# A change to a kernel

A Trainium2 kernel in Tile. Each change is traced through the code before it is run; then its result is given, and at the end why.

## The inputs

From the reference program:

~~~python
D_MODEL = 1024
BATCH = 1
SEQ = 512
DEPTH = 1
N_HEADS = 8
HEAD_DIM = 64
D_ATT = N_HEADS * HEAD_DIM
IDX_HEADS = 8
IDX_DIM = 32
TOPK_MAX = 256
Q_BLOCK = 128
D_RNN = 1024
RNN_BLOCKS = 16
RNN_BW = D_RNN // RNN_BLOCKS
CONV_W = 4
LRU_C = 8.0
D_FF = 2816
EPS = 1e-6
SPLITS = (D_ATT, HEAD_DIM, HEAD_DIM, IDX_HEADS * IDX_DIM, IDX_DIM, IDX_HEADS,
          D_RNN, D_RNN, D_MODEL, D_MODEL)
N_IN = sum(SPLITS)
kernel_name = "hybrid_dsa_rglru_macaron"
_drawn_inputs = setup_inputs
def setup_inputs(seed: int = 0) -> dict:
    key = jax.random.key(seed)
    ks = jax.random.split(key, 24)
    f32 = jnp.float32
    def w(k, shape, fan_in):
        return jax.random.normal(k, shape, f32) * (fan_in ** -0.5)
    def gain(k, shape):
        return 1.0 + 0.01 * jax.random.normal(k, shape, f32)
    u = jax.random.uniform(ks[13], (DEPTH, D_RNN), f32, minval=0.9, maxval=0.999)
    a0 = u ** (1.0 / LRU_C)
    lam = jnp.log(a0) - jnp.log1p(-a0)
    return {
        "x": jax.random.normal(ks[0], (BATCH, SEQ, D_MODEL), f32),
        "ffn1_norm": gain(ks[1], (DEPTH, D_MODEL)),
        "ffn1_wg": w(ks[2], (DEPTH, D_MODEL, D_FF), D_MODEL),
        "ffn1_wu": w(ks[3], (DEPTH, D_MODEL, D_FF), D_MODEL),
        "ffn1_wd": w(ks[4], (DEPTH, D_FF, D_MODEL), D_FF),
        "mix_norm": gain(ks[5], (DEPTH, D_MODEL)),
        "w_in": w(ks[6], (DEPTH, D_MODEL, N_IN), D_MODEL),
        "conv_w": w(ks[7], (DEPTH, CONV_W, D_RNN), CONV_W),
        "conv_b": 0.01 * jax.random.normal(ks[8], (DEPTH, D_RNN), f32),
        "rg_wa": w(ks[9], (DEPTH, RNN_BLOCKS, RNN_BW, RNN_BW), RNN_BW),
        "rg_ba": 0.01 * jax.random.normal(ks[10], (DEPTH, D_RNN), f32),
        "rg_wx": w(ks[11], (DEPTH, RNN_BLOCKS, RNN_BW, RNN_BW), RNN_BW),
        "rg_bx": 0.01 * jax.random.normal(ks[12], (DEPTH, D_RNN), f32),
        "rg_lam": lam,
        "w_att_proj": w(ks[14], (DEPTH, D_ATT, D_MODEL), D_ATT),
        "w_rnn_proj": w(ks[15], (DEPTH, D_RNN, D_MODEL), D_RNN),
        "w_out": w(ks[16], (DEPTH, D_MODEL, D_MODEL), D_MODEL),
        "ffn2_norm": gain(ks[17], (DEPTH, D_MODEL)),
        "ffn2_wg": w(ks[18], (DEPTH, D_MODEL, D_FF), D_MODEL),
        "ffn2_wu": w(ks[19], (DEPTH, D_MODEL, D_FF), D_MODEL),
        "ffn2_wd": w(ks[20], (DEPTH, D_FF, D_MODEL), D_FF),
        "final_norm": gain(ks[21], (D_MODEL,)),
    }
def setup_inputs(seed=0):
    import zlib
    import numpy as np
    out = dict(_drawn_inputs(seed))
    spreads = {}
    factors = {'ffn1_norm': 8.0,
     'mix_norm': 7.183,
     'conv_b': 12.101,
     'rg_ba': 64.0,
     'rg_bx': 64.0,
     'ffn2_norm': 55.463,
     'final_norm': 30.109}
    for name, (base, spread) in spreads.items():
        noise = np.random.default_rng([zlib.crc32(name.encode()), seed]).standard_normal(out[name].shape)
        drawn = base * np.exp(spread * noise) if base else spread * noise
        out[name] = __import__('jax').numpy.asarray(drawn.astype(out[name].dtype))
    for name, factor in factors.items():
        out[name] = (out[name] * factor).astype(out[name].dtype)
    return out
~~~

## The kernel

This version passes the check below. Parts that the changes do not touch are left out, as marked.

~~~python
from contextlib import ExitStack
import numpy as np
import concourse.bass as bass
import concourse.tile as tile
from concourse import mybir
from concourse._compat import with_exitstack
from concourse.masks import make_identity
F32 = mybir.dt.float32
F32R = mybir.dt.float32r
AF = mybir.ActivationFunctionType
ALU = mybir.AluOpType
P = 128
S = 512
D = 1024
KD = D // P
DFF = 2816
KF = DFF // P
# ... lines 18 to 20 left out
QB = 128
NQ = S // QB
# ... lines 23 to 54 left out
V_G1, V_GM, V_G2, V_GF = 0, 8, 16, 24
# ... lines 56 to 64 left out
        self.ready, self.read, self.writer, self.table = {}, {}, {}, None
# ... lines 66 to 76 left out
    def add(self, which, cost, outs, ins):
        start = self.time[which]
        for i in ins:
            start = max(start, self.seen(i, which))
        for o in outs:
            start = max(start, self.ready.get(self.key(o), -1.0), self.read.get(self.key(o), -1.0))
        end = self.time[which] = start + cost
        for i in ins:
            self.read[self.key(i)] = max(end, self.read.get(self.key(i), 0.0))
        for o in outs:
            self.ready[self.key(o)], self.writer[self.key(o)] = end, which
# ... lines 88 to 96 left out
        self.ready[self.key(out)] = self.read[self.key(src)] = self.time["DMA"] + lag
# ... lines 98 to 110 left out
class Stage:
# ... lines 112 to 114 left out
    def add(self, name, engine, dur, needs, fn, lag=0.0, at=0.0):
        needs = [(n, 0.0) if type(n) is str else n for n in needs]
        self.ops[name] = dict(engine=engine, dur=dur, needs=needs, fn=fn, lag=lag, at=at)
    def run(self, free, chain):
# ... lines 119 to 132 left out
        while left:
# ... lines 134 to 149 left out
            for at, name in sorted(starts):
                e = ops[name]["engine"]
                late, since, held = best[e]
# ... lines 153 to 194 left out
    def dma_start(self, out, src, **kw):
        self.plan.copy(out, src, self.which)
        return self.engine.dma_start(out, src, **kw)
# ... lines 198 to 209 left out
def hybrid_kernel(ctx, tc, xt, xrow, vec, w1s, w1u, w1d, wm, wki, wrg, watt, wrnn, wout, w2u, w2d, gf, out):
    nc = tc.nc
    plan = Plan()
    V, A = plan.engine("DVE", nc.vector), plan.engine("ACT", nc.scalar)
    G, T = plan.engine("POOL", nc.gpsimd), plan.engine("PE", nc.tensor)
    Q = plan.engine("SP", nc.sync)
    const = ctx.enter_context(tc.tile_pool(name="const", bufs=1))
# ... lines 217 to 223 left out
    wsp = ctx.enter_context(tc.tile_pool(name="wsp", bufs=3))
    tmp = ctx.enter_context(tc.tile_pool(name="tmp", bufs=4))
    patt = ctx.enter_context(tc.tile_pool(name="patt", bufs=3))
    small = ctx.enter_context(tc.tile_pool(name="small", bufs=4))
# ... lines 228 to 231 left out
    WMAX = KD * P
    mixing, loans = [], []
    def nm(s):
        cnt[0] += 1
        return f"{s}_{cnt[0]}"
    def slot(dt=F32, name="s", last=False):
        if loans and last:
            return loans.pop()
        if mixing:
            plan.free("slot", SLOTS - 2 * COUPLES)
            held = plan.live["slot"]
            spare = [h for h in mixing if plan.key(h) not in held]
            if spare and dt is F32:
                return plan.take("slot", spare[-last])
        return plan.take("whole", plan.take("slot", big.tile([P, S], dt, tag="slot", name=nm(name))))
    def couple(dt=F32, name="c"):
        return plan.take("couple", couples.tile([P, WMAX], dt, tag="couple", name=nm(name)))
    def work(name="t", cols=S):
        return plan.take("tmp", tmp.tile([P, cols], F32, tag="tmp", name=nm(name)))
    def awork(name="a"):
        return patt.tile([P, S], F32, tag="att", name=nm(name))
    def psum(tag="mm"):
        return psp.tile([P, S], F32, tag=tag, name=nm(tag))
    def psaux():
        return psum("aux")
# ... lines 257 to 260 left out
    mean = const.tile([P, P], F32, name="mean")
    epst = const.tile([P, 1], F32, name="epst")
    acc = resid.tile([P, S], F32, name="acc")
    rstd = resid.tile([P, S], F32, name="rstd")
    def col(base, k):
        return vt[:, base + k:base + k + 1]
    def wtiles(cols):
        r = raw.tile([P, WMAX], F32, tag="raw", name=nm("wr"))[:, :cols]
        h = wsp.tile([P, WMAX], F32R, tag="wh", name=nm("wh"))[:, :cols]
        l = wsp.tile([P, WMAX], F32R, tag="wl", name=nm("wl"))[:, :cols]
# ... lines 271 to 274 left out
    def wload(src, cols):
        r, h, l = wtiles(cols)
        Q.dma_start(r, src)
        wsplit(r, h, l)
        return h, l
    def mm3(ps, w, c, y, start, stop):
        h, l = w
        yh, yl = y
        T.matmul(ps, h[:, c], yh, start=start, stop=False)
        T.matmul(ps, h[:, c], yl, start=False, stop=False)
        T.matmul(ps, l[:, c], yh, start=False, stop=stop)
    def gemm(ps, w, ys, ks, first=True, last=True, m=P, since=0, upto=None):
        n = len(ks)
        for i, k in list(enumerate(ks))[since:upto]:
# ... lines 289 to 292 left out
    def square(k, sq, E):
        if E is A:
# ... lines 295 to 304 left out
            plan.drop(sq)
    def norm_tile(k, g, sums=True):
        if sums:
            norm_sum(k)
        yh, yl = slot(F32R, "yh"), slot(F32R, "yl")
        A.activation(yh, x[k], AF.Copy, scale=col(g, k))
        V.scalar_tensor_tensor(yl, x[k], col(g, k), f(yh), op0=ALU.mult, op1=ALU.subtract)
# ... lines 312 to 339 stand in the diff
        yield waits("ACT", pb)
        A.activation(rstd[:, blocks[0] * QB:(blocks[-1] + 1) * QB], pb, AF.Copy)
    def norm_rest(steps):
        for _ in steps:
            pass
    lo, hi = slice(0, HS), slice(HS, S)
    def operand_steps(add, g, soon, free_when):
        moving.update((n, [None] * (KD // 2)) for n in ("n11", "b21", "t2", "t1", "r", "q", "n22"))
        held, pa, pb, pairs, taken = [], {}, {}, {}, []
        def place(name):
            if free_when() and not taken:
                taken.append(True)
                for k in ("pth", "ptl"):
                    t = ptp.tile([P, NQ * S], F32R, tag=k, name=nm("cm"))
                    held.extend(t[:, i * S:(i + 1) * S] for i in range(NQ))
            return held.pop(0) if held and (g != V_G2 or name in ("n11", "b21")) else slot(F32R, "cm")
# ... lines 356 to 364 left out
        def rounding(name, j, src, sign, both):
            def go():
                o = moving[name][j] = place(name)
                A.activation(o[:, lo], src(), AF.Copy, scale=sign)
                if both:
                    A.activation(o[:, hi], src(), AF.Copy, scale=-sign)
            return go
        def operand(name, j, src, needs, sign=1.0):
# ... lines 373 to 382 left out
            else:
                add(key, "POOL", 0.9, [key + "h"], lambda: G.dma_start(moving[name][j][:, hi], src(), accum_op=ALU.add), lag=5.5)
# ... lines 385 to 401 left out
    class Halves:
        def __init__(self, *tiles):
            self.tiles = tiles
        def __getitem__(self, key):
            rows_, c = key
            i, start = divmod(c.start or 0, S)
            return self.tiles[i][rows_, start:(c.stop or WMAX) - i * S]
    class Group:
        pass
    def group(wu, n, j, soon=False, first=True):
# ... lines 412 to 439 left out
        def sums(n=(0, 1)):
# ... lines 441 to 455 left out
    def ffn_up(y, wu, n0, hs, plain, g, waiting=(), given=(), ahead=None, begin=None, early=None, more=None):
# ... lines 457 to 461 left out
        raws, split_, sums, gates = list(given), [], [], []
# ... lines 463 to 469 left out
            h, l = (wsp.tile([P, WMAX], F32R, tag=t, name=nm(t)) for t in ("wh", "wl"))
# ... lines 471 to 488 left out
        units, spare = {}, halves_[KF - plain:]
# ... lines 490 to 501 left out
        at = {step: i for i, step in enumerate(stream)}
        def pair_tile(*ids):
            t = [wsp.tile([P, WMAX], F32R, tag=t, name=nm(t)) for t in ("wh", "wl")]
# ... lines 505 to 671 left out
        def all_products(times, at_, before, waiting, free_when):
# ... lines 673 to 678 left out
                split_.append(tuple(wsp.tile([P, WMAX], F32R, tag=t, name=nm(t)) for t in ("wh", "wl")))
# ... lines 680 to 686 left out
                add(f"wl{d}", "DVE", 1.14, [f"wh{d}"], lambda d=d: V.tensor_sub(split_[d][1], raws[d], f(split_[d][0])))
            for n, (pg, pu_) in enumerate(waiting):
# ... lines 689 to 705 left out
            for d, (n, j) in enumerate(direct):
# ... lines 707 to 712 left out
                if d or not times.get("begun"):
                    pe(f"D{d}.0", 2.72, [f"wl{d}"] + [f"{k}{m}" for k in "gu" for m in range(2) if waiting and n % 2], half(0))
# ... lines 715 to 748 left out
                add(f"wl.{i}", "DVE", 0.61, [f"wh.{i}"], lambda i=i, part=part: V.tensor_sub(part()[1], source(i), f(part()[0])))
# ... lines 750 to 779 left out
                add(f"l{o_}", "DVE", 0.62, [f"r{o_}"], lambda i=i, w=w: V.tensor_sub(units[i][1], ws[w].s2, f(units[i][0])))
# ... lines 781 to 835 left out
            for i in range(len(stream)):
                for n, parts_ in enumerate(ahead(i - len(stream))):
# ... lines 838 to 841 left out
                    for k, (engine, dur, fn, _) in enumerate(parts_):
                        name = f"T{i}.{n}.{k}"
# ... lines 844 to 850 left out
        def first_tiles():
# ... lines 852 to 854 left out
            norm = norm_steps(acc)
            h, l = (wsp.tile([P, WMAX], F32R, tag=t, name=nm(t)) for t in ("wh", "wl"))
# ... lines 857 to 870 left out
            all_products(dict(before=6.8, free=dict(PE=0.0, ACT=0.6, DVE=0.6, POOL=6.4)), dict(x=2.9, s=11.4), 1, waiting,
                         lambda: len(split_) > 3)
        def second_tiles():
            given_, (splits, groups) = early
            raws.extend(given_)
            ws.extend(groups)
            split_.extend(splits)
            norm = norm_steps(acc)
            sums.append(psum("aux"))
            gemm(sums[0], split_[0], y, range(KD), last=False, upto=KD // 2)
            for _ in range(3):
                next(norm)
            gemm(sums[0], split_[0], y, range(KD), first=False, last=False, since=KD // 2, upto=KD - 2)
            norm_rest(norm)
            gemm(sums[0], split_[0], y, range(KD), first=False, since=KD - 2)
            all_products(dict(begun=0.7, free=dict(PE=0.0, ACT=0.0, DVE=-0.5, POOL=0.0)), dict(x=-1.5, s=-1.5), 0, (),
# ... lines 887 to 896 left out
    def block_down(wd, plain, pairs, sums, made=None):
# ... lines 898 to 901 left out
            steps += run_(3, 6) + run_(7) + [(7, x_), (3, x_)] + run_(3, 6, None)
        else:
            steps += run_(3) + [(3, x_), (7, x_)] + run_(7)
        steps += [(4, x_), None] + run_(4)
        index = {s: i for i, s in enumerate(steps)}
        tasks = {}
        def task(i, *fs):
            tasks.setdefault(i, []).extend(fs)
        def blocks(b, n):
            return wd[b * (pairs // 2) + n]
        units, turned, ra, raws, s3 = {}, {}, {}, {}, {}
        def fetch(key, i):
            def load():
                raws[key] = raw.tile([P, WMAX], F32, tag="raw", name=nm("wr"))
                if type(i) is not int:
                    Q.dma_start(raws[key][:, :i.shape[-1]], i)
                    return
                late = not made and key in ((4, 0), (4, 1))
                (G if late else Q).dma_start(raws[key], wd[i])
            return [("SP", 0.6, load, False)]
        def unit(i, *srcs, n=None):
            n = n or WMAX // len(srcs)
            cols = n * len(srcs)
            def high():
                units[i // 2] = [wsp.tile([P, WMAX], F32R, tag=t, name=nm(t)) for t in ("wh", "wl")]
                for k, src in enumerate(srcs):
                    A.activation(units[i // 2][0][:, k * n:(k + 1) * n], src(), AF.Copy)
            def low():
                h, l = units[i // 2]
                for k, src in enumerate(srcs):
                    c = slice(k * n, (k + 1) * n)
                    V.tensor_sub(l[:, c], src(), f(h[:, c]))
            return [("ACT", 0.05 + 0.93 * cols / WMAX, high, True), ("DVE", 0.06 + 1.09 * cols / WMAX, low, True)]
# ... lines 935 to 937 left out
        def difference(n):
            ra[n] = two(slot(F32, "cr"))
            V.tensor_sub(ra[n], a(n, hi), b(n, hi))
        def reduced(n):
            if made:
                V.tensor_sub(a(n, hi), a(n, hi), a(n, lo))
            else:
                t = two(slot(F32, "cr"))
                A.activation(t, a(n, lo), AF.Copy, scale=-1.0)
                G.dma_start(a(n, hi), t, accum_op=ALU.add)
        SRC = {1: lambda n: a(n, lo), 5: lambda n: a(n, hi), 6: lambda n: a(n, lo), 3: lambda n: b(n, hi),
               7: lambda n: ra[n], 4: lambda n: a(n, lo), 2: lambda n: b(n, lo)}
        def operand(p, n):
            sign, made_ = -1.0 if p in (1, 3) else 1.0, []
            def high():
                made_.extend((slot(F32R, "ch"), slot(F32R, "cl")))
                for k in range(2):
                    c = (lo, hi)[k]
                    turned[p, 2 * n + k] = tuple(t[:, c] for t in made_)
                A.activation(two(made_[0]), SRC[p](n), AF.Copy, scale=sign)
# ... lines 958 to 967 left out
        def joined_base(n, k, row):
            if n == len(joined):
                joined.append(couple(F32, "sj"))
            Q.dma_start(joined[n][:, k * S:(k + 1) * S], rest(row))
        def joined_add(n, k, src):
            G.dma_start(joined[n][:, k * S:(k + 1) * S], src(), accum_op=ALU.add)
        if made:
            for at, n, k, row in ((-5, 0, 0, 2), (-4, 0, 1, 0), (-3, 1, 0, 2), (-2, 1, 1, 1)):
                task(at, [("SP", 0.6, lambda n=n, k=k, row=row: joined_base(n, k, row), False)])
            for at, n, k, src in ((1, 0, 0, lambda: rest(3)), (2, 1, 0, lambda: rest(0)), (10, 0, 1, lambda: joined[0][:, :S]),
                                  (20, 1, 1, lambda: joined[0][:, S:])):
                task(at, lambda n=n, k=k, src=src: joined_add(n, k, src))
        else:
            parts_ = {}
            def joined_load(row):
                parts_[row] = slot(F32, "sj")
                Q.dma_start(parts_[row], rest(row))
# ... lines 985 to 988 left out
            for at, row in ((-9, 0), (-8, 1), (3, 2), (5, 3)):
                task(at, [("SP", 0.6, lambda row=row: joined_load(row), False)])
            for at, o, m, n in ((20, "w5", 2, 3), (21, 2, 2, 0), (22, 0, 0, "w5"), (23, 1, 1, 0)):
                task(at, lambda o=o, m=m, n=n: joined_sum(o, m, n))
        used = []
        for i in range(0, len(steps), 2):
            st = steps[i]
            p, j = st
            if j == pairs:
                if not made:
                    srcs = [lambda k=k: parts_[k] for k in {1: (0, 1), 5: ("w5", 0), 3: (1, 2), 4: (3,)}[p]]
                    task(i - 4, unit(i, *srcs, n=S))
                    continue
                if p in (5, 7):
                    task(i - 4, unit(i, lambda n=(5, 7).index(p): joined[n]))
# ... lines 1004 to 1006 left out
                task(i - 4, unit(i, lambda key=key, c=src.shape[-1]: raws[key][:, :c], n=src.shape[-1]))
# ... lines 1008 to 1010 left out
            if p in (1, 4, 2):
                key = (p, n)
                used.append([i - 4, key, {1: 0, 2: 1, 4: 3}[p] * (pairs // 2) + n])
                srcs = [lambda key=key: raws[key]]
            elif made:
                key = (p, n)
                used.append([i - 4, key, made[p][n]])
                srcs = [lambda key=key: raws[key]]
            elif p == 7:
                srcs = [lambda n=n, k=k: s3[n][k] for k in range(2)]
            else:
                srcs = [lambda n=n: sums[n]]
            if p == 1:
                task(j, lambda n=n: difference(n))
            if p == 2:
                task(i, lambda n=n: reduced(n))
            if p == 5 and not made:
                def base(n=n):
                    sums.append(couple(F32, "sm"))
                    Q.dma_start(sums[n], blocks(2, n))
                def add(n=n):
                    G.dma_start(sums[n], blocks(3, n), accum_op=ALU.add)
                at = SUMS_AT[n]
                task(at, [("SP", 0.6, base, False)])
                task(at + 3, [("POOL", 1.2, add, False)])
            if p == 7 and not made:
# ... lines 1037 to 1047 stand in the diff
                task(index[5, j] - 3, second)
            if p == 3 and not made:
                def fourth(n=n):
                    G.dma_start(sums[n], blocks(1, n), accum_op=ALU.add)
                task(index[6, j] - 3, fourth)
            before = {1: 6, 6: 6, 7: i - index[5, j] - 1, 4: i - (index[7, j] if made else index[3, j] + 6)}.get(p, 5)
            if p == 6:
                task(i - before - 1, lambda n=n: V.tensor_sub(a(n, lo), b(n, hi), a(n, hi)))
            if p == 4:
                task(i - before - 1, lambda n=n: V.tensor_sub(a(n, lo), b(n, lo), a(n, lo)))
            task(i - before, operand(p, n))
            task(i - 4, unit(i, *srcs))
        used.sort(key=lambda u: u[0])
        for n, (first, key, i) in enumerate(used):
# ... lines 1062 to 1065 left out
            task(at, fetch(key, i))
        def parts_of(t):
            return t if type(t) is list else [("DVE", 0.4, t, False)]
        def tasks_at(i):
            for t in tasks.pop(i, ()):
                for _, _, fn, _ in parts_of(t):
                    fn()
        def take(i):
            return [parts_of(t) for t in tasks.pop(i, ())]
        d.take, d.task = take, task
        d.ends = [{st[0]: i for i, st in way if st} for way in (list(enumerate(steps))[::-1], enumerate(steps))]
        d.steps, d.index, d.tasks, d.tasks_at, d.units, d.turned = steps, index, tasks, tasks_at, units, turned
        return d
    def joined_operands(d, hs):
# ... lines 1080 to 1082 left out
            return [("DVE", 0.35, lambda: V.tensor_sub(o(), m(), n()), False)]
        def operand(p, src, sign=1.0):
            def high():
                t = slot(F32R, "cx")
                d.turned[p, joined_] = t[:, lo], t[:, hi]
                A.activation(t[:, lo], src(), AF.Copy, scale=sign)
                if sign > 0:
                    A.activation(t[:, hi], src(), AF.Copy, scale=-1.0)
            def low():
                h, l = d.turned[p, joined_]
                if sign > 0:
                    G.dma_start(l, src(), accum_op=ALU.add)
# ... lines 1095 to 1100 left out
        for n, parts_ in enumerate(turns_):
            d.task(JOINED_AT + n * JOINED_EVERY, parts_)
    ADDS = {1: [(0, 0, -1)], 5: [(1, 1, 1)], 6: [(1, 0, -1)], 3: [(1, 0, -1)], 7: [(1, 1, 1)], 2: [(0, 0, 1)], 4: [(0, 1, 1)]}
    CHAIN = {6: 1, 7: 1, 4: 1, 3: 5}
    V.memset(mean, 1.0 / D)
    V.memset(epst, EPS)
    make_identity(nc, ident)
    idle_ps, ones = psaux(), nc.const_aps.tensor(1.0, [P, P], F32)
# ... lines 1109 to 1112 left out
    firsts = [(raw.tile([P, WMAX], F32, tag="raw", name=nm("wr")), *(wsp.tile([P, WMAX], F32R, tag=t, name=nm(t)) for t in ("wh", "wl")))
              for _ in range(KD // 2 - 1)]
    firsts.append([couple(dt, "wf") for dt in (F32, F32R, F32R)])
    AH = [ptp.tile([P, NQ * S], F32, tag=k, name=nm("ahead")) for k in ("pth", "ptl")]
# ... lines 1117 to 1130 left out
        warm = small.tile([P, 1], F32, tag="st", name="warm")
# ... lines 1132 to 1161 left out
    sums = []
    d1 = block_down(w1d, PLAIN1, PAIRS1, sums)
# ... lines 1164 to 1167 left out
    def decay():
        zt = slot(F32, "zt")
        z, e, s_, s2 = (zt[:, 8 * i:8 * i + 8] for i in range(4))
        lam = vt[:, V_LAM:V_LAM + 8]
        A.activation(z, lam, AF.Abs)
        A.activation(e, z, AF.Exp, scale=-1.0)
        yield
        V.tensor_scalar(z, e, 2.0, None, op0=ALU.add)
        V.reciprocal(z, z)
        V.tensor_mul(s_, e, z)
        V.tensor_mul(s2, s_, s_)
# ... lines 1179 to 1183 left out
        V.scalar_tensor_tensor(cc, cc, 1.0, s_, op0=ALU.add, op1=ALU.mult)
        V.tensor_scalar(z, lam, -1.0, 0.0, op0=ALU.mult, op1=ALU.max)
        V.scalar_tensor_tensor(cc, cc, 2.0, z, op0=ALU.mult, op1=ALU.add)
        V.tensor_scalar(cc, cc, -8.0, None, op0=ALU.mult)
        V.tensor_scalar(hb, hb, 0.5, None, op0=ALU.mult)
# ... lines 1189 to 1195 left out
    for n, job in enumerate(jobs):
# ... lines 1197 to 1204 left out
    def mixer_fetch():
        if len(mixer_raws) < len(loads_):
            job = loads_[len(mixer_raws)]
            n, m = KD, columns(job)[1]
            r = raw.tile([P, WMAX], F32, tag="raw", name=nm("wr"))
            Q.dma_start(r[:, :n * m], kinds[job[0]](int(job[1:])))
            mixer_raws.append(r)
    def mixer_begin():
# ... lines 1213 to 1219 stand in the diff
                v = lambda t, w: t[:, :n * w].rearrange("p (k c) -> p k c", c=w)
                rv, hv = v(r, m), v(h, P)
                A.activation(hv[:, :, 0:m], rv, AF.Copy)
                A.activation(hv[:, :, m:64], rv[:, :, 0:64 - m], AF.Copy)
            mixer_begun.append((r, h, l))
    def mixer_prepare():
        if len(mixer_ws) < len(mixer_begun):
            n, m = KD, columns(loads_[len(mixer_ws)])[1]
            r, h, l = mixer_begun[len(mixer_ws)]
            if m == P:
                V.tensor_sub(l, r, f(h))
            else:
                v = lambda t, w: t[:, :n * w].rearrange("p (k c) -> p k c", c=w)
                rv, hv = v(r, m), v(h, P)
                V.tensor_sub(hv[:, :, 64:64 + m], rv, f(hv[:, :, 0:m]))
            mixer_ws.append((h, l))
    y, banks1 = [], {}
    steps, index, last = d1.steps, d1.index, len(d1.steps) - TAIL
    firsts1, lasts1 = d1.ends
    xr1, ssr, turned1 = [], const.tile([P, 2 * NQ], F32, name="ssr"), {}
# ... lines 1240 to 1243 left out
    def load_rows(s_, half):
        if not xr1:
            for t in ("pth", "ptl"):
                xr1.append(ptp.tile([P, NQ * S], F32, tag=t, name=nm("xr")).rearrange("p (m c) -> p m c", m=2))
        c = slice(half * S, (half + 1) * S)
        Q.dma_start(xr1[s_][:, :, c], xrow[s_ * HS:(s_ + 1) * HS, c].rearrange("(m p) c -> p m c", m=2))
    def chain1(p, m):
        key = CHAIN.get(p, p), m
        if key not in banks1:
            banks1[key] = psum("aux" if p == 2 else "mm")
        return banks1[key]
    def products1(i, ms=range(2)):
        if steps[i] is None:
            return
        h, l = (t[:, i % 2 * S:(i % 2 + 1) * S] for t in d1.units[i // 2])
        p, j = steps[i]
        sh, sl = d1.turned[p, j]
        starts = p in (1, 2, 5) and i == firsts1[p]
        opens = dict(skip_group_check=p not in (1, 2, 5))
        for m in ms:
            o, th, tl = chain1(p, m), sh[:, m * QB:(m + 1) * QB], sl[:, m * QB:(m + 1) * QB]
            T.matmul(o, th, h, start=starts, stop=False, **opens)
            T.matmul(o, tl, h, start=False, stop=False, **opens)
            T.matmul(o, th, l, start=False, stop=i == lasts1[p], **opens)
    def result1(p, m, s_, half, sign):
        r = rows1(2 * s_ + m, half)
        V.scalar_tensor_tensor(r, chain1(p, m), 0.5 * sign, r, op0=ALU.mult, op1=ALU.add)
    def results1(i):
        st = steps[i]
        if st and i == lasts1[st[0]]:
            for a in ADDS[st[0]]:
                for m in range(2):
                    result1(st[0], m, *a)
    def square_row(m, half):
        A.activation(work("sq"), rows1(m, half), AF.Square, accum_out=ssr[:, half * NQ + m:half * NQ + m + 1])
    def spread_row(m, half):
        u, turned1[m, half] = work("xp"), awork("xq")
        A.copy(bits(u).rearrange("p (k h t) -> p k h t", k=NQ, h=2), bits(rows1(m, half)).rearrange("p (k t h) -> p k h t", k=NQ, h=2))
        nc.sync.dma_start_transpose(bits(turned1[m, half]).rearrange("p (g r) -> p g r", r=QB), bits(u))
    def merge_row(m, half):
        src = bits(turned1.pop((m, half))).rearrange("p (k h r) -> p k r h", k=NQ, h=2)
        for i in range(2):
            to = bits(xs[2 * half + i]).rearrange("p (k r h) -> p k r h", k=2, h=2)
            A.copy(to[:, :, m * QB:(m + 1) * QB, :], src[:, 2 * i:2 * i + 2])
    def upper_half(k):
        y.append((slot(F32R, "yh"), slot(F32R, "yl")))
        A.activation(y[k][0][:, hi], x[k][:, hi], AF.Copy, scale=col(V_GM, k))
# ... lines 1291 to 1310 stand in the diff
        cs = decay()
        turn_ = lasts1[7]
        for i in range(last):
            if i in (turn_ - 1, turn_ + 1):
                for m in range(2):
                    for k in (0, 1) if i < turn_ else (0, 2):
                        products1(i + k, (m,))
            elif i not in (turn_, turn_ + 3):
# ... lines 1319 to 1324 left out
            if i > index[6, 0]:
                next(cs, None)
            for f_, args in late1.pop(i, ()):
                f_(*args)
        results1(last - 1)
        assert not late1
        for m in range(2):
# ... lines 1332 to 1340 stand in the diff
            ends.extend(aux() for _ in range(2))
        for k in range(NQ):
            T.transpose(ends[k // 2][:, (k % 2 * 2 + m) * QB:(k % 2 * 2 + m + 1) * QB], rows1(m, 1)[:, k * QB:(k + 1) * QB], ident)
        if not m:
            return
        for k in range(NQ):
            src, (h, l) = ends[k // 2][:, k % 2 * HS:(k % 2 + 1) * HS], y[NQ + k]
            A.activation(h[:, lo], src, AF.Copy, scale=col(V_GM, NQ + k))
            V.scalar_tensor_tensor(l[:, lo], src, col(V_GM, NQ + k), f(h[:, lo]), op0=ALU.mult, op1=ALU.subtract)
        for t, pt in zip(xs[2:], ends):
            A.activation(t.rearrange("p (k r) -> p k r", k=2)[:, :, :HS], pt.rearrange("p (k r) -> p k r", k=2), AF.Copy)
        plan.drop(*ends)
# ... lines 1353 to 1358 stand in the diff
        r, w = slot(F32, "gr")[:, :2 * P], slot(F32R, "gw")
        h, l = w[:, :2 * P], w[:, 2 * P:]
        G.dma_start(r, wrg[t])
        yield waits("ACT", r)
        A.activation(h, r, AF.Copy)
        yield waits("DVE", h)
        V.tensor_sub(l, r, f(h))
# ... lines 1366 to 1372 left out
    AM, ready = {}, set()
    def aux():
        return plan.take("aux", psaux())
# ... lines 1376 to 1379 left out
    def due(item, slack=None):
        if item[0] is None:
            return True
        which, tiles, na, nt, ns, key, nm, nw, late, nr = item[0]
        now = plan.time["PE"]
# ... lines 1385 to 1387 left out
        if key and key not in ready:
# ... lines 1389 to 1391 left out
        if nw > plan.free("tmp", 4) or nm > plan.free("mm", 4) or na > plan.free("aux", 4) or nt > plan.free("att", 3) or ns > plan.free("slot", SLOTS - 2 * COUPLES):
            return False
        if slack is not None and which != "PE" and plan.time[which] > now + slack * (1 + (which == "ACT") * AS):
            return False
        margin = EARLY if which != "PE" else -late
# ... lines 1397 to 1405 left out
    def masks():
        first = slot(F32, "am")
        G.memset(first[:, :QB], 0.0)
        G.affine_select(out=first[:, :QB], in_=first[:, :QB], pattern=[[-1, QB]], base=0,
                        channel_multiplier=1, compare_op=ALU.is_ge, fill=-NEG)
        yield waits("PE", KI, key="KI")
        steps = [(qb, h) for qb in range(1, NQ) for h in range(8)]
        ams, pls, rls = {}, {}, {}
        for n in range(len(steps) + 4):
            if n >= 4:
                qb, h = steps[n - 4]
                nk = (qb + 1) * QB
                rl = rls.pop((qb, h))
# ... lines 1419 to 1443 left out
            if n < len(steps):
                qb, h = steps[n]
                nk = (qb + 1) * QB
                yield waits("PE", QI[h], aux=1, key=h + 1)
# ... lines 1448 to 1452 left out
    def top_keys():
        for _ in range(1, NQ):
# ... lines 1455 to 1459 left out
            for r in range(TOPK // 8):
                m8 = small.tile([P, 8], F32, tag="m8", name=nm("m8"))
# ... lines 1462 to 1467 left out
    def head(qb, half, j, out, before):
# ... lines 1469 to 1475 left out
        yield waits("PE", QS[h], KL, aux=1)
# ... lines 1477 to 1481 left out
        st = small.tile([P, 4], F32, tag="st", name=nm("st"))
# ... lines 1483 to 1495 left out
        yield waits("ACT", st)
        A.activation(pm[:, :nk], pm[:, :nk], AF.Copy, scale=st[:, 2:3])
        yield waits("PE", pm, aux=1)
# ... lines 1499 to 1517 left out
        yield waits("PE", ptl, aux=1)
# ... lines 1519 to 1560 left out
    def second_weights():
        for pair in AT:
            plan.drop(*pair)
        t = [ptp.tile([P, NQ * S], F32, tag=k, name=nm("ahead")) for k in ("pth", "ptl")]
        raws = [q[:, i * WMAX:(i + 1) * WMAX] for q in t for i in range(2)]
        for i, r in enumerate(raws):
            Q.dma_start(r, w2u[i // 2, i % 2])
# ... lines 1568 to 1575 left out
        for i in (2, 3):
            h, l = couple(F32R, "wh"), couple(F32R, "wl")
            wsplit(raws[i], h, l)
# ... lines 1579 to 1586 left out
        early.extend((raws, (splits, [o for o, *_ in groups])))
        for r in raws[:2]:
            h, l = (wsp.tile([P, WMAX], F32R, tag=t, name=nm(t)) for t in ("wh", "wl"))
# ... lines 1590 to 1594 left out
    made = {p: [scratch.tile([P, WMAX + 16], F32, name=f"w{p}{n}")[:, :WMAX] for n in range(PAIRS2 // 2)] for p in (5, 7, 6, 3)}
    def sums_ahead():
# ... lines 1597 to 1600 left out
        for i in range(len(todo_) + 3):
# ... lines 1602 to 1605 left out
            if i >= 3:
                p, n = todo_[i - 3]
                nc.gpsimd.dma_start(made[p][n], second[p](n), accum_op=ALU.add)
# ... lines 1609 to 1611 left out
    def run_jobs():
# ... lines 1613 to 1615 left out
        for i, job in enumerate(jobs):
            ys, then = uses[job[0]](int(job[1:]))
            n, m = columns(job)
            load, at_ = place_[i]
# ... lines 1620 to 1623 left out
            for k in range(n):
                if i == 0 and k in (0, 2):
                    turn_rows(k // 2)
                if m == P:
                    mm3(ps, ws[load], slice(at_ + k * P, at_ + (k + 1) * P), ys[k], k == 0, k == n - 1)
                else:
                    if k:
                        T.matmul(ps[:m, :], ws[load][0][:, k * P:k * P + m], ys[k][1], start=False, stop=False)
# ... lines 1632 to 1638 stand in the diff
                    mixer_fetch()
                if k in (1, 5) and i > order[f"x{KD - 1}"] + 1 and not turning:
                    next(adding, None)
                if k == 5 and i >= len(jobs) - KD:
                    next(sooner, None)
                if k == n - 1:
                    if load != place_.get(i + 1, (None,))[0]:
# ... lines 1646 to 1652 left out
    wi = const.tile([P, NQ * 8], F32, name="wi")
# ... lines 1654 to 1659 left out
    def index_key(ps):
# ... lines 1661 to 1673 left out
        ready.add("KI")
    def index_query(t):
        def then(ps):
# ... lines 1677 to 1686 left out
            for j in range(4):
                q = QI[4 * t + j]
                for g, src in enumerate((qh, ql, qh, ql)):
                    yield waits("PE", src)
                    Q.dma_start(f(q[32 * g:32 * g + 32, :]), f(src[32 * j:32 * j + 32, :]))
                    yield waits("SP")
                ready.add(4 * t + j + 1)
# ... lines 1694 to 1700 stand in the diff
            if k < KD:
                yield waits("DVE", rstd, tmps=1)
                t = work("yf")
                V.scalar_tensor_tensor(t, x[k], col(V_GM, k), rstd, op0=ALU.mult, op1=ALU.mult)
                if k < COUPLES:
                    yield waits("ACT", t)
                    hl = couple(F32R, "yn")
# ... lines 1708 to 1713 left out
            if k:
                t, h, l = held.pop(0)
# ... lines 1716 to 1719 left out
    def key_value(ps):
        yield waits("DVE", ps, rstd, key="KI", tmps=1)
        kv, kw = work("kv"), joint.pop()
# ... lines 1723 to 1725 left out
        yield waits("PE", kw, aux=1, slots=3, rounded=3)
# ... lines 1727 to 1730 left out
        for b in range(NQ):
            T.transpose(pv[:, b * QB:(b + 1) * QB], kw[:, b * QB:(b + 1) * QB], ident)
# ... lines 1733 to 1737 left out
        blocks = pv.rearrange("p (b c) -> p b c", c=QB)
        pvv = blocks[:, :, 64:128]
# ... lines 1740 to 1743 left out
        V.tensor_scalar(wi.rearrange("p (b c) -> p b c", c=8), blocks[:, :, 32:40], 8 ** -0.5, 32 ** -0.5,
                        op0=ALU.mult, op1=ALU.mult)
        ready.add("wi")
# ... lines 1747 to 1749 left out
    def query(t):
        def then(ps):
# ... lines 1752 to 1754 left out
            for j in range(2):
                A.activation(QS[2 * t + j][o[j], :], ps[o[j], :], AF.Copy, scale=-1.0)
# ... lines 1757 to 1761 left out
            if t == 3:
# ... lines 1763 to 1765 left out
                ready.add("QS")
        return then
    def recurrent(t):
        def then(ps):
# ... lines 1770 to 1793 left out
            yield waits("PE", *xs, rgw[t][1], mm=2)
# ... lines 1795 to 1848 left out
        A.activation(small.tile([P, NQ], F32, tag="st", name=nm("warm"))[:, :1], epst, AF.Sigmoid)
# ... lines 1850 to 1899 left out
        V.scalar_tensor_tensor(m, m, 1.0, ps, op0=ALU.add, op1=ALU.mult)
# ... lines 1901 to 1908 left out
        V.scalar_tensor_tensor(sg, sg, 1.0, ps, op0=ALU.add, op1=ALU.mult)
# ... lines 1910 to 1925 left out
    def output(t):
        def then(ps):
# ... lines 1928 to 1931 left out
            if t < KEPT:
# ... lines 1933 to 1935 left out
                yield waits("PE", to)
# ... lines 1937 to 1952 left out
        for at in ATT:
# ... lines 1954 to 1989 left out
    steps, index, units, turned, tasks_at = d2.steps, d2.index, d2.units, d2.turned, d2.tasks_at
# ... lines 1991 to 2011 left out
        key = CHAIN.get(p, p), m
        if key not in banks:
# ... lines 2014 to 2028 left out
    def rows(m, half):
# ... lines 2030 to 2041 left out
        for half in range(2):
# ... lines 2043 to 2045 left out
    def squares(m, half, ss, E=A):
# ... lines 2047 to 2059 left out
    def norm_root(m):
        ss = norms[m]
        A.activation(ss[:, 3:4], ss[:, 2:3], AF.Sqrt, scale=1.0 / D, bias=ss[:, 1:2])
        rs = norms[m] = st_("rs", "m8")
# ... lines 2064 to 2067 left out
    def scaled(m, E=Q):
        rs, o = norms[m][:, 0:1], [slot(F32, "o") for _ in range(2)]
        A.activation(o[0], rows(m, 0), AF.Copy, scale=rs)
        E.dma_start(out[m * QB:(m + 1) * QB, :S], o[0])
        V.scalar_tensor_tensor(o[1], rows(m, 1), rs, gb[1], op0=ALU.mult, op1=ALU.mult)
        Q.dma_start(out[m * QB:(m + 1) * QB, S:], o[1])
    late, first7, last3 = {}, index[7, 0], lasts_[3]
    then = lambda i, f_, *a: late.setdefault(i, []).append((f_, a))
    for (m, half), at_ in MERGES.items():
# ... lines 2077 to 2087 left out
    with tc.manual_schedule(engines=ENGINES):
# ... lines 2089 to 2109 left out
        V.scalar_tensor_tensor(r, chain(4, 0), 0.5, r, op0=ALU.mult, op1=ALU.add)
# ... lines 2111 to 2114 left out
        V.scalar_tensor_tensor(r, chain(4, 1), 0.5, r, op0=ALU.mult, op1=ALU.add)
# ... lines 2116 to 2119 left out
        rs = norms[0][:, 0:1]
        A.activation(o0, rows(0, 0), AF.Copy, scale=rs)
# ... lines 2122 to 2124 left out
        V.tensor_scalar(o1, o1, rs, None, op0=ALU.mult)
        Q.dma_start(out[:QB, S:], o1)
        norm_root(1)
        o0, o1, rs, c = slot(F32, "o"), slot(F32, "o"), norms[1][:, 0:1], out[QB:2 * QB]
        A.activation(o0, rows(1, 0), AF.Copy, scale=rs)
# ... lines 2130 to 2138 left out
def _layout(i):
    def blocks(d, plain):
        pairs = KF - plain >> 1
        t = d[0].reshape(KF, P, 2, S)
        both = t[plain:].reshape(pairs // 2, 2, 2, P, 2, S).transpose(4, 2, 0, 3, 1, 5).reshape(2 * pairs, P, 2 * S)
        rest = t[:plain].reshape(plain // 2, 2, P, 2, S).transpose(3, 0, 2, 1, 4).reshape(plain, P, 2 * S)
        return np.concatenate([both, rest])
# ... lines 2146 to 2184 left out
~~~

## The check

Each version is built for the chip and then run in the instruction-level simulator with its race detector on. The run must end, and the outputs must be finite and agree with the reference within bounds. A version can fail by a data race, a semaphore race, a deadlock, NaN or inf, wrong values, a read of memory that it has not written, or a refusal by the build. The simulator fills memory that was never written with NaN and refuses most reads of bytes that still belong to an earlier tile. Tile gives a tile its slot at its first write; tiles of one tag take their slots in the order in which the code first writes them, while other ready work may be reordered; a deadlock over slots is found when the kernel is built.

## Change 1, to the kernel above

~~~diff
--- before.py
+++ after.py
@@ -312,28 +312,24 @@
         return yh, yl
     def waits(which, *tiles, aux=0, att=0, slots=0, key=None, mm=0, tmps=0, late=LATE, rounded=0):
         return which, tiles, aux, att, slots, key, mm, tmps, late, rounded
-    def norm_steps(*sums, blocks=range(NQ), total=None):
-        n = len(blocks)
+    def norm_steps(*sums, blocks=range(NQ)):
+        pc, n = psaux(), len(blocks)
+        for i, a in enumerate(sums):
+            if i:
+                yield waits("PE", a)
+            for j, b in enumerate(blocks):
+                T.matmul(pc[:, j * QB:(j + 1) * QB], a[:, b * QB:(b + 1) * QB], mean, start=i + j == 0,
+                         stop=i == len(sums) - 1 and j == n - 1)
+        yield waits("ACT", pc)
         sd = small.tile([P, NQ], F32, tag="st", name=nm("sd"))[:, :n]
-        if total is not None:
-            yield waits("DVE", total)
-            V.tensor_add(sd, total[:, :n], total[:, n:])
-            yield waits("ACT", sd)
-            A.activation(sd, sd, AF.Sqrt, scale=1.0 / D, bias=epst)
-        else:
-            pc = psaux()
-            for i, a in enumerate(sums):
-                if i:
-                    yield waits("PE", a)
-                for j, b in enumerate(blocks):
-                    T.matmul(pc[:, j * QB:(j + 1) * QB], a[:, b * QB:(b + 1) * QB], mean, start=i + j == 0,
-                             stop=i == len(sums) - 1 and j == n - 1)
-            yield waits("ACT", pc)
-            A.activation(sd, pc.rearrange("p (b c) -> p b c", c=QB)[:, :n, 0], AF.Sqrt, bias=epst)
+        A.activation(sd, pc.rearrange("p (b c) -> p b c", c=QB)[:, :n, 0], AF.Sqrt, bias=epst)
         yield waits("DVE", sd)
         rs = small.tile([P, NQ], F32, tag="m8", name=nm("rs"))[:, :n]
         V.reciprocal(rs, sd)
         yield waits("PE", rs, late=0.1)
+        yield from spread_root(rs, blocks)
+    def spread_root(rs, blocks):
+        n = len(blocks)
         pb = psaux()[:, :n * QB]
         for j in range(n):
             T.transpose(pb[:, j * QB:(j + 1) * QB], rs[:, j:j + 1].to_broadcast([P, P]), ident)
@@ -1037,11 +1033,17 @@
                 def base(n=n, k=0):
                     s3.setdefault(n, []).append(slot(F32, "s3"))
                     Q.dma_start(s3[n][k], blocks(2, n)[:, k * S:(k + 1) * S])
+                def other(n=n, k=0):
+                    s3[n].append(slot(F32, "s1"))
+                    Q.dma_start(s3[n][-1], blocks(0, n)[:, k * S:(k + 1) * S])
                 def add(n=n, k=0):
-                    G.dma_start(s3[n][k], blocks(0, n)[:, k * S:(k + 1) * S], accum_op=ALU.add)
-                for k in range(2):
-                    task(i + k - 14, lambda base=base, k=k: base(k=k))
-                    task(i + k - 12, lambda add=add, k=k: add(k=k))
+                    V.tensor_add(s3[n][k], s3[n][k], s3[n].pop(k + 1))
+                task(i - 14, base)
+                task(i - 13, other)
+                task(i - 6, add)
+                task(i - 12, lambda base=base: base(k=1))
+                task(i - 11, lambda other=other: other(k=1))
+                task(i - 5, lambda add=add: add(k=1))
             if p == 6 and not made:
                 def second(n=n):
                     G.dma_start(sums[n], blocks(0, n), accum_op=ALU.add)
@@ -1213,7 +1215,7 @@
         if len(mixer_begun) < len(loads_):
             n, m = KD, columns(loads_[len(mixer_begun)])[1]
             r = mixer_raws[len(mixer_begun)]
-            h, l = (wsp.tile([P, WMAX], F32R, tag=t, name=nm(t)) for t in ("wh", "wl"))
+            h, l = (wsp.tile([P, WMAX], F32R, tag=t, name=nm(t)) for t in ("wh", "wl")) if m == P else (couple(F32R, "wk"), None)
             if m == P:
                 A.activation(h, r, AF.Copy)
             else:
@@ -1291,20 +1293,21 @@
         V.scalar_tensor_tensor(y[k][1][:, hi], x[k][:, hi], col(V_GM, k), f(y[k][0][:, hi]), op0=ALU.mult, op1=ALU.subtract)
     late1 = {}
     then1 = lambda i, f_, *a: late1.setdefault(i, []).append((f_, a))
-    for i, (s_, half) in zip((1, 2, 8, 14), ((0, 0), (1, 1), (1, 0), (0, 1))):
+    for i, (s_, half) in zip((3, lasts1[1], lasts1[2], firsts1[7]), ((0, 0), (1, 1), (1, 0), (0, 1))):
         then1(i, load_rows, s_, half)
-    for p, s_, half, at in ((2, 0, 0, (2, 4, 8)), (3, 1, 0, (2, 4, 8)), (7, 1, 1, (1, 3, 7))):
+    for p, s_, half, at in ((2, 0, 0, (2, 4, 11)), (3, 1, 0, (2, 4, 10)), (7, 1, 1, (1, 3, 8))):
         for m in range(2):
             then1(lasts1[p] + at[0] + m, spread_row, 2 * s_ + m, half)
             then1(lasts1[p] + at[1] + m, square_row, 2 * s_ + m, half)
             then1(lasts1[p] + at[2] + m, merge_row, 2 * s_ + m, half)
     for k in range(KD // 2):
-        then1(lasts1[3] + 10 + k, lambda k=k: y.append(norm_tile(k, V_GM, False)))
-        then1(lasts1[7] + 8 + k // 2, upper_half, k + KD // 2)
+        then1(lasts1[7] + 2 + k, lambda k=k: y.append(norm_tile(k, V_GM, False)))
     for n in range(RAWS):
         then1(index[4, 3 + 2 * n] - 4, mixer_fetch)
-    then1(index[4, 4], mixer_begin)
-    then1(index[4, 4], mixer_prepare)
+    for j in (4, 6):
+        then1(index[4, j], mixer_begin)
+        then1(index[4, j], mixer_prepare)
+    then1(index[4, 6], lambda: A.activation(small.tile([P, 4], F32, tag="st", name=nm("root"))[:, :1], epst, AF.Sqrt))
     with tc.manual_schedule(engines=ENGINES):
         assert min(d1.tasks) >= 0
         plan.clear()
@@ -1332,9 +1335,15 @@
             for i in range(last, len(steps)):
                 products1(i, (m,))
             result1(4, m, *ADDS[4][0])
-            square_row(m, 1)
-        mixer_begin()
-        mixer_prepare()
+            if not m:
+                square_row(0, 1)
+                for k in range(KD // 2, KD):
+                    upper_half(k)
+        square_row(1, 1)
+        sd, rs1 = (small.tile([P, NQ], F32, tag=t, name=nm("rs")) for t in ("st", "m8"))
+        V.tensor_add(sd, ssr[:, :NQ], ssr[:, NQ:])
+        A.activation(sd, sd, AF.Sqrt, scale=1.0 / D, bias=epst)
+        V.reciprocal(rs1, sd)
     ends = []
     def turn_rows(m):
         if not ends:
@@ -1353,6 +1362,7 @@
         for t in ("pth", "ptl"):
             q = ptp.tile([P, NQ * S], F32R, tag=t, name=nm("QI"))
             QI.extend(q[:, j * S:(j + 1) * S] for j in range(4))
+        ready.add("rows")
     rgw, turning = {}, []
     def gate_weights(t):
         yield waits("PE", slots=2, rounded=1)
@@ -1632,7 +1642,7 @@
                     T.matmul(ps[:64 + m, :], ws[load][0][:, k * P:k * P + 64 + m], ys[k][0], start=k == 0, stop=k == n - 1)
                     if not k:
                         T.matmul(ps[:m, :], ws[load][0][:, k * P:k * P + m], ys[k][1], start=False, stop=False)
-                if k == 1 and not at_:
+                if k == 1 + (not i) and not at_:
                     mixer_begin()
                 if k == 3 and not at_:
                     mixer_prepare()
@@ -1694,7 +1704,8 @@
             plan.drop(qh, ql)
         return then
     def normalize():
-        yield from norm_steps(total=ssr)
+        yield waits("PE", rs1, key="rows", late=0.1)
+        yield from spread_root(rs1, range(NQ))
         ready.add("norm")
         held = []
         for k in range(KD + 1):
~~~

### Trace

1. The hunks in order.
 - `norm_steps` loses its `total` branch. Its tail becomes `spread_root` (tag "aux").
 - The `p == 7 and not made` block replaces an accumulating DMA with a second load `other` and a Vector add (list `s3[n]`, tag "slot").
 - `mixer_begin` takes a `couple` tile for narrow weights.
 - The `late1` times of row loads, spreads, squares, merges, `norm_tile`, `upper_half` and mixer steps move.
 - The end of the scheduled block computes `rs1`, and `upper_half` moves there.
 - `turn_rows` adds "rows" to `ready`.
 - One `k` condition in `run_jobs` changes.
 - `normalize` starts from `rs1`.

2. `norm_steps`. Do callers that step it by count still match? For one sum the yields are `waits("ACT", pc)`, `waits("DVE", sd)`, `waits("PE", rs, late=0.1)`, then the one on `pb`. The old else branch had the same four. `second_tiles` calls `next(norm)` three times, then `norm_rest(norm)`, so it lands in the same places. Closed by `yield from spread_root(rs, blocks)`, which carries the old tail and its own `n = len(blocks)`.

3. The `s3` hunk. The unchanged base is:
`s3.setdefault(n, []).append(slot(F32, "s3"))`
`Q.dma_start(s3[n][k], blocks(2, n)[:, k * S:(k + 1) * S])`.
Before the change, base(0) and base(1) were the only appends, so index `k` was always the tile just appended. Does that hold with `other` in between? Name the tiles b0, o0, b1, o1 and run one `n` by hand:
 - at i-14, base(0): list [b0]; `s3[n][0]` = b0 receives block 2, columns 0:512.
 - at i-13, other(0): list [b0, o0]; `s3[n][-1]` = o0 receives block 0, columns 0:512.
 - at i-12, base(k=1): the append gives [b0, o0, b1]. The DMA then writes `s3[n][1]`, which is o0 and not b1. o0 now holds block 2, columns 512:1024.
 - at i-11, other(k=1): list [b0, o0, b1, o1]; `s3[n][-1]` = o1 receives block 0, columns 512:1024.

4. Do the adds repair the indices? `add` is `V.tensor_add(s3[n][k], s3[n][k], s3[n].pop(k + 1))`, and Python evaluates the first two arguments before the pop.
 - at i-6, add(k=0): output b0, inputs b0 and `pop(1)` = o0. The list becomes [b0, b1, o1]. b0 gets block 2's first half plus block 2's second half, a wrong finite sum.
 - at i-5, add(k=1): output b1, input b1, and `pop(2)` = o1. The list becomes [b0, b1].
 b1 is read here. Its only earlier mention is the append at i-12.

5. Could another line write b1 before i-5? The printed accesses to `s3` are base, other, add and the consumer `srcs = [lambda n=n, k=k: s3[n][k] for k in range(2)]`, which reads at i-4. `slot` only takes a tile and passes it to `plan.take`, and the printed code issues no memset on it. The hunk covers lines 1037 to 1047 without a gap, so no unseen line lies inside these closures.

6. Could the task order make index 1 equal b1? That needs base(1) to run before other(0), or after add(k=0). They are keyed i-12, i-13 and i-6. `tasks.setdefault(i, [])` and `tasks.pop(i, ())` work per step, so the walk takes i-13 first and i-6 last. The defaults `n=n` and the bound `base=base`, `other=other`, `add=add` give each pair its own list, so the same sequence occurs for the first, a middle and the last `n`. Finding: for every `n`, the add at i-5 reads a tile whose data nothing has written.

7. What do those bytes hold? Tile gives b1 its slot at its first write, and that write is the output of the very instruction that reads it. The input is then memory never written, or bytes left by an earlier tile of tag "slot". Both are reads that the check refuses. The wrong b0 sum of step 4 would appear only as output values, later than a refused read.

8. Slot pressure in the same hunk: four slots per `n` are held around i-11 to i-6 instead of two. The value of SLOTS and the other live slots are left out, so no total can be formed. Operand legality is fine: all three operands of the add are fp32 SBUF tiles of 512 columns on the Vector engine, and the fault is independent of engine rules.

9. Mixer hunk. Does the missing `l` reach an instruction? For m != P, `mixer_begin` writes parts of `hv`, and `mixer_prepare` runs `V.tensor_sub(hv[:, :, 64:64 + m], rv, f(hv[:, :, 0:m]))`; `l` is used only if `m == P`. The `couple` tile has WMAX = 1024 columns, equal to 8 x 128. It closes there.

10. Row loads. Is (1, 0), loaded at `lasts1[2]`, read earlier? Its first adds are those of products 6 and 3. `reduced` runs at the steps of 2 and rewrites `a(n, hi)`, which `SRC[5]` then reads. `second` at `index[5, j] - 3` and `fourth` at `index[6, j] - 3` suggest 5, 6, then 3. The head of `steps` is left out, but these data dependences favour 2 before 5 and 6. Rows (0, 1) are read only by `ADDS[4]`, at the end, and are loaded at `firsts1[7]`. No fault is shown.

11. `y` order: `norm_tile` appends entries 0 to 3 at `lasts1[7] + 2` to `+ 5`. `upper_half` appends 4 to 7 after the loop, and `assert not late1` stands between. The old schedule also used `lasts1[7] + 9`, the latest new merge step. `y[k]` matches its index.

12. `rs1`: `square_row` writes `ssr` columns 0 to 3 for half 0, 6 and 7 from product 7, and 4 and 5 at the end. All eight columns are written before `V.tensor_add(sd, ssr[:, :NQ], ssr[:, NQ:])`. The Trainium skill warns that same-engine program order alone does not make a read of a fresh statistic safe. Here sd crosses from Vector to Scalar and back to `V.reciprocal`, on tracked tiles. `normalize` waits for "rows", which `turn_rows(1)` adds after its drop and allocations, reached at i = 0, k = 2. It closes.

13. Weighing. The read of the second `s3` tile in step 6 is certain on every schedule and precedes any output comparison. The wrong sum in b0 is also certain but is met later as values. Extra slot pressure could give a build-time deadlock, only a possibility because the counts are left out. The forecast is a refused read of unwritten memory or of an earlier tile's bytes at `add(k=1)`.

Verdict before the run: it reads memory that it has not written, or goes out of bounds (chance of passing: 3 in 100).

### Result

The version read memory that it had not written, or went out of bounds.

~~~text
RuntimeError: Attempt to read data for sbuf tensor s3_548_3192 (id: 505) accessed memory that's potentially conflicting with
  - cl_551_3208 (line 246, id: 508)
~~~

## Trying a fix

Steps 3 to 6 found this: s3_548 is b1, read by add(k=1) with no load in it, while cl_551 is a later tile of tag "slot" from line 246. base must write the tile it appended, so index -1 there suffices; other and the pops already fit.

~~~diff
--- before.py
+++ after.py
@@ -1033,5 +1033,5 @@
                 def base(n=n, k=0):
                     s3.setdefault(n, []).append(slot(F32, "s3"))
-                    Q.dma_start(s3[n][k], blocks(2, n)[:, k * S:(k + 1) * S])
+                    Q.dma_start(s3[n][-1], blocks(2, n)[:, k * S:(k + 1) * S])
                 def other(n=n, k=0):
                     s3[n].append(slot(F32, "s1"))
~~~

b1 is now loaded at i-12, o0 keeps block 0's first half, and the two pops leave b0 and b1 with the right sums. The new risk is that b1 takes its slot seven steps earlier, so four slots are really held and a slot deadlock is possible; SLOTS is left out. A second fault in the moved row loads or the rs1 path could also have been hidden, but the trace closes those, so a pass is expected. Chance of passing: 87 in 100.

The patched version passed the check.

The run confirms that the version passes with both loads of `base` landing in the tiles they append; it was not run on a chip. The patch cures the fault and gives up nothing of the change. A separate container for the tiles of `other` would serve too. The forecast says of the row loads that "the trace closes those", but step 10 says only "No fault is shown". That `s3_548` is b1 is likely; the message names no list entry.

## Why change 1 failed

The rule is Python list indexing in the code: `s3[n][k]` names the tile just appended only when the list held exactly `k` entries before that append. Before the change `base` was the only one to append to `s3[n]`, so `s3[n][k]` was that tile.

A chip would be harmed (not run). By the code, b0 becomes the two halves of block 2 added together, and b1 adds stale bytes to block 0's second half.

The trace in hindsight. Steps 3 and 4 decided it, and steps 5 and 6 closed the escapes.

Step 8 is false for the failing version: "four slots per `n` are held around i-11 to i-6". By the first-write rule that step 7 itself uses, only b0, o0 and o1 hold slots then, which is three; b1 takes its own at i-5. The patched version does write all four by i-11 and still builds, so the deadlock doubt of step 8 is settled for this check.

Step 1 is false where it lists spreads and squares among the `late1` times that move: the diff keeps the first two offsets of each `at` tuple, (2, 4), (2, 4) and (1, 3), and changes only the merge offset.

The patched version also keeps the mixer, row-load and `rs1` changes of steps 9 to 12; it passed with all of them together, and none was run alone. Step 10 rested partly on the left-out head of `steps`. Its claim that rows (0, 1) are "read only by `ADDS[4]`" is too narrow: `square_row(0, 1)`, `square_row(1, 1)` and `turn_rows` read them too, but only after the result of product 4, so its conclusion stands.

To carry over. When a change adds a second kind of append to a list that other closures index by a fixed `k`, replay the appends and pops in task order and check that each index still names the tile just created.
